# A change to a kernel

A Trainium2 kernel in raw Bass. Each change is traced through the code before it is run; then its result is given, and at the end why.

## The inputs

From the reference program:

~~~python
D_MODEL = 1024
BATCH = 1
SEQ = 512
DEPTH = 2
DEC_BATCH = 1
DEC_SEQ = 64
PAST_LEN = 256
CHUNK = 64
Q_BLOCK = 128
N_EVEN = (DEPTH + 1) // 2
N_ODD = DEPTH // 2
DEEP_ALPHA = (2.0 * DEPTH) ** 0.25
DEEP_BETA = (8.0 * DEPTH) ** -0.25
EPS = 1e-6
D_FF = 2816
GDN_H = 4
GDN_DK = 128
GDN_DV = 128
GDN_CONV = 4
GDN_QKV = GDN_H * (2 * GDN_DK + GDN_DV)
MLA_H = 4
MLA_NOPE = 128
MLA_ROPE = 64
MLA_V = 128
MLA_Q_LORA = 256
MLA_KV_LORA = 128
MLA_SCALE = (MLA_NOPE + MLA_ROPE) ** -0.5
ROPE_THETA = 10000.0
OFF_Z = GDN_QKV
OFF_B = OFF_Z + GDN_H * GDN_DV
OFF_A = OFF_B + GDN_H
OFF_QA = OFF_A + GDN_H
OFF_KVA = OFF_QA + MLA_Q_LORA
IN_COLS = OFF_KVA + MLA_KV_LORA + MLA_ROPE
MIX_OUT = GDN_H * GDN_DV + MLA_H * MLA_V
S5_M = 16
S5_G = D_MODEL // S5_M
S5_P = 64
kernel_name = 'hybrid_streaming_gdn_mla_s5'
~~~

The reference program's inputs, by name, type and shape:

~~~text
x_prompt: float32 [1, 512, 1024]
x_sample: float32 [1, 64, 1024]
c_prompt: float32 [1, 1024]
c_sample: float32 [1, 1024]
cache_mla_latent: float32 [1, 1, 256, 128]
cache_mla_krope: float32 [1, 1, 256, 64]
state_gdn: float32 [1, 1, 4, 128, 128]
state_gdn_conv: float32 [1, 1, 3, 1536]
state_s5_re: float32 [1, 1, 64, 64]
state_s5_im: float32 [1, 1, 64, 64]
w_ada: float32 [2, 1024, 9216]
b_ada: float32 [2, 9216]
ln_g: float32 [2, 3, 1024]
ln_b: float32 [2, 3, 1024]
w_ff_in: float32 [2, 2, 1024, 5632]
w_ff_out: float32 [2, 2, 2816, 1024]
w_mix_in: float32 [1, 1024, 2504]
gdn_conv_w: float32 [1, 4, 1536]
gdn_a_log: float32 [1, 4]
gdn_dt_bias: float32 [1, 4]
gdn_norm_w: float32 [1, 128]
mla_q_norm: float32 [1, 256]
mla_w_q_b: float32 [1, 256, 768]
mla_kv_norm: float32 [1, 128]
mla_w_kv_b: float32 [1, 128, 1024]
w_mix_out: float32 [1, 1024, 1024]
s5_lambda_re: float32 [1, 64, 64]
s5_lambda_im: float32 [1, 64, 64]
s5_log_dt: float32 [1, 64]
s5_b_re: float32 [1, 64, 64, 16]
s5_b_im: float32 [1, 64, 64, 16]
s5_c_re: float32 [1, 64, 16, 64]
s5_c_im: float32 [1, 64, 16, 64]
s5_d: float32 [1, 1024]
s5_w_glu: float32 [1, 1024, 1024]
s5_w_out: float32 [1, 1024, 1024]
~~~

## The kernel

This version passes the check below. Parts that the changes do not touch are left out, as marked.

~~~python
from contextlib import ExitStack
import numpy as np
import concourse.bass as bass
from concourse import mybir
F32 = mybir.dt.float32
F32R = mybir.dt.float32r
ALU = mybir.AluOpType
ACT = mybir.ActivationFunctionType
AX = mybir.AxisListType
P = 128
D = 1024
KD = D // P
SEQ, DEC = 512, 64
TOKENS = SEQ + DEC
HALF = TOKENS // 2
FT = 22
SEGS = ((0, 12), (12, 10))
HS = 12
# ... lines 19 to 21 left out
CH = 64
# ... lines 23 to 31 left out
HEADS = 4
SUB = 8
NC = TOKENS // SUB
NCP = SEQ // SUB
PAIRS = 32
CONV = 4
QT = 12
PADW = (CONV - 1) + SEQ + (CONV - 1) + DEC
# ... lines 40 to 56 left out
STREAM = (feed_forward_blocks(0) + (("mix_in", 10), ("mla", 2), ("mix_out", KD)) + feed_forward_blocks(1)
# ... lines 58 to 67 left out
class Chain:
    def __init__(self, eng, sem):
        self.eng, self.sem, self.n = eng, sem, 0
    def step(self, ins):
        self.n += 1
        ins.then_inc(self.sem, 1)
        self.eng.wait_ge(self.sem, self.n)
def trunk(nc, i, o):
    stack = ExitStack()
    sem = lambda name: stack.enter_context(nc.semaphore(name))
# ... lines 78 to 80 left out
    W0 = A0 + 2 * HS * TOKENS * 4
    E0 = W0 + 6 * BLOCK * 4
    TOP = 229344
    class Region:
        def __init__(self, at, end):
            self.at, self.end = at, end
        def __call__(self, name, shape, dt=F32):
            words = 1
            for s in shape[1:]:
                words *= s
            t = nc.alloc_sbuf_tensor_at(name, shape, dt, offset=self.at)
            self.at += -(-words * 4 // 32) * 32
            assert self.at <= self.end, (name, self.at, self.end)
            return t
# ... lines 95 to 104 left out
    ident = re("ident", [P, P])
# ... lines 106 to 115 left out
    E1 = re.at
# ... lines 117 to 121 left out
    uf = nc.alloc_sbuf_tensor_at("uf", [P, KD, TOKENS], F32, offset=A0)
# ... lines 123 to 137 left out
    ps = nc.alloc_psum_tensor("ps", [P, 8, 512], F32)
# ... lines 139 to 153 left out
    s_blk = sem("block_product_done")
# ... lines 155 to 159 left out
    s_hl = sem("hidden_ready")
# ... lines 161 to 174 left out
    s_out = sem("outputs_stored")
    first = {}
    n = 0
    for name, count in STREAM:
        first[name] = n
        n += count
    n_blocks = n
    done = lambda name: first[name] + dict(STREAM)[name]
# ... lines 183 to 219 left out
    def product(pe, name, b, tiles, kk, mov_hi, mov_lo, ready=None):
# ... lines 221 to 238 left out
    def head(pe, name, n):
# ... lines 240 to 253 left out
        for b in range(2):
# ... lines 255 to 258 left out
            mm.then_inc(s_blk, 1)
    def tail(pe, name, n, kk, mov_hi, mov_lo):
# ... lines 261 to 275 left out
        mm.then_inc(s_blk, 1)
        for k in range(kk):
            mm = half_step(pe, g + 1, 1, 1, kk, hi, lo, 1, k)
        mm.then_inc(s_blk, 1)
    def out_tensor(pe, name, n, kk, mov_hi, mov_lo, ready=None):
        for b in range(KD - 2):
            if b >= 2:
                pe.wait_ge(s_evac, first[name] + b - 1)
# ... lines 284 to 292 left out
    def ffn_tensor(pe, f):
        n_ln = (0, 2, 3, 5)[f]
        for s, (j0, n) in enumerate(SEGS):
# ... lines 296 to 301 left out
            hidden = lambda k: pe.wait_ge(s_hl, h0 + (n - 2 if k == 0 else n)) if k in (0, n - 2) else None
# ... lines 303 to 307 left out
    def ffn_scalar(act, f):
        for s, (j0, n) in enumerate(SEGS):
            g0 = first[f"in{f}{s}"]
            for b in range(n):
                split_hi(act, g0 + b + 2)
# ... lines 313 to 328 stand in the diff
                split_lo(dve, g0 + b + 2)
                dve.wait_ge(s_sg, h0 + b + 1)
                dve.tensor_tensor(halves(hf[:, b % 2, :]), pair(2 * (b % 2) + 1), halves(sg[:, b % 2, :]),
# ... lines 332 to 335 left out
                dve.tensor_tensor(h_lo[:, b, :], hf[:, b % 2, :], h_hi[:, b, :].bitcast(F32),
                                  ALU.subtract).then_inc(s_hl, 1)
# ... lines 338 to 343 stand in the diff
                    split_lo(dve, first[f"out{f}0"] + b + 2)
# ... lines 345 to 352 stand in the diff
                                        scalar=res_gate[:, site, b, st:st + 1], in1=x[:, b, lo:hi], op0=ALU.mult,
                                        op1=ALU.add)
    def residual(dve, name, site, b):
        dve.wait_ge(s_blk, first[name] + b + 1)
        residual_part(dve, site, b, 0, HALF, 0)
        residual_second_half(dve, site, b)
# ... lines 359 to 374 stand in the diff
        return t[:, k, a * HALF:a * HALF + HALF]
    def mean_tile(pe, k, a):
        return pe.matmul(pair(1)[:, a, :], mean_w[:, :], half(x, k, a), start=k == 0, stop=k == KD - 1)
    def late_mean(pe, n, a):
        if a == 0:
            pe.wait_ge(s_ra, 2 * n + 2)
        else:
            pe.wait_ge(s_evac, done(LN_NAMES[n]))
# ... lines 383 to 414 left out
    def u_scalar(act, n, a):
        act.wait_ge(s_sv, n + 1)
        if n == 4:
            act.wait_ge(s_blk, done("out21"))
        lo, hi = (0, HALF) if a == 0 else (HALF, SEQ)
        for k in range(KD):
# ... lines 421 to 424 left out
            if n != 4:
                wait_modulated(act, n, a, k)
                act.activation(half(u_hi, k, a), half(u_f32, k, a), ACT.Copy).then_inc(s_uhi, 1)
    def u_sample(dve, n, k):
        if n:
            dve.wait_ge(s_nrm, ln_count(n - 1, 1, k))
        dve.tensor_scalar(span(u_full(n)[:, k, :], 1), span(x[:, k, :], 1), u_scale[:, n, k, 1:2],
                          u_shift[:, n, k, 1:2], ALU.mult, ALU.add).then_inc(s_us, 1)
    def wait_modulated(eng, n, a=1, k=KD - 1):
        eng.wait_ge(s_uf, ln_count(n, a, k))
        if a:
            eng.wait_ge(s_us, KD * n + k + 1)
    nth = lambda n: n - (n > 4)
    def u_gpsimd(pool, n):
        for a in range(2):
            for k in range(KD):
                pool.wait_ge(s_uhi, ln_count(nth(n), a, k))
                pool.tensor_tensor(half(u_lo, k, a), half(u_f32, k, a), half(u_hi, k, a).bitcast(F32),
                                   ALU.subtract).then_inc(s_up, 1)
# ... lines 444 to 556 left out
        link = chains["dve"].step
# ... lines 558 to 714 left out
    def mix_in_vector(dve):
# ... lines 716 to 719 left out
        W = PADW - 3
        for b in range(6):
            split_lo(dve, g_in + b + 2)
            dve.wait_ge(s_evac, g_in + b + 1)
            for m_ in range(2):
# ... lines 725 to 727 left out
                for a in range(CONV):
                    wcol = cols[:, C_CONV + 4 * t + a:C_CONV + 4 * t + a + 1]
                    if a:
                        dve.wait_ge(s_conv, 4 * t + a)
                        ins = dve.scalar_tensor_tensor(out=ctmp[:, m_, 0:W], in0=xp[:, t, a:a + W],
                                                       scalar=wcol, in1=ctmp[:, m_, 0:W],
                                                       op0=ALU.mult, op1=ALU.add)
                    else:
                        ins = dve.tensor_scalar(ctmp[:, m_, 0:W], xp[:, t, 0:W], wcol, None, ALU.mult)
# ... lines 737 to 742 left out
    def norms_scalar(act):
        act.wait_ge(s_qkv, QT)
        act.wait_ge(s_evac, g_in + 10)
        step = lambda ins, n_: (ins.then_inc(s_ga, 1), act.wait_ge(s_ga, n_))
# ... lines 747 to 766 left out
    def norms_vector(dve):
# ... lines 768 to 791 left out
        for j in range(10):
            dve.wait_ge(s_rb, j + 1)
            spread = pair(1 + j % 3)
            if j < 8:
                ins = dve.tensor_tensor(halves(qkv[:, j, :]), halves(qkv[:, j, :]), spread, ALU.mult)
# ... lines 797 to 833 left out
    def bank(n_, rows_=P, width=P):
# ... lines 835 to 940 left out
    def gdn_vector(dve):
        link = chains["dve"].step
        mask = lambda m_, n_: masks[0:n_, m_:m_ + 1, 0:n_].broadcast_to([n_, HEADS, n_])
        def scaled(b, t0, n_):
# ... lines 945 to 953 left out
            for h in range(HEADS):
                ins = dve.tensor_scalar(pt[0:n_, 4 * b + h, 0:n_], bank(0, n_, n_)[:, h, :], col(1, h), 0.0,
# ... lines 956 to 962 left out
            for h in range(HEADS):
                dve.tensor_scalar(kp[0:n_, h, :], bank(3, n_)[:, h, :], col(2, h), None, ALU.mult)
                dve.tensor_scalar(kd[0:n_, 4 * b + h, :], bank(3, n_)[:, h, :], col(3, h), None, ALU.mult)
                ins = dve.tensor_scalar(vp[0:n_, h, :], bank(4, n_)[:, h, :], col(0, h), None, ALU.mult)
            ins.then_inc(s_kv[w], 1)
            dve.wait_ge(s_de[w], 2 * j + 2)
            for h in range(HEADS):
                ins = dve.scalar_tensor_tensor(out=dl[0:n_, h, 0:n_], in0=bank(1, n_, n_)[:, h, :], scalar=col(0, h),
# ... lines 971 to 978 left out
        def start(b, n_):
# ... lines 980 to 982 left out
            one = ident[0:n_, 0:n_].rearrange("p (a c) -> p a c", a=1).broadcast_to([n_, HEADS, n_])
# ... lines 984 to 1042 left out
    def scan_vector(dve):
        all_blocks_done(dve)
        dve.memset(st[:, 0, :, :], 0.0).then_inc(s_st, 1)
        for c in range(9):
# ... lines 1047 to 1050 left out
            rows_ = slice(r0, r0 + CH)
# ... lines 1052 to 1055 left out
            for h in range(HEADS):
                ins = dve.scalar_tensor_tensor(out=st[:, s, h, :], in0=st[:, s, h, :], scalar=ge[:, h, c:c + 1],
# ... lines 1058 to 1105 left out
    def onorm_vector(dve):
# ... lines 1107 to 1113 left out
        def low(h):
            dve.wait_ge(s_ru, 10 + h + 1)
            dve.wait_ge(s_oh, h + 1)
            dve.tensor_tensor(u_lo[:, h, :], og[:, h, :], u_hi[:, h, :].bitcast(F32), ALU.subtract).then_inc(s_ol, 1)
# ... lines 1118 to 1215 left out
    def mla_scalar(act):
# ... lines 1217 to 1236 left out
        for n in range(NU + 2):
# ... lines 1238 to 1244 left out
            if 1 <= n <= NU:
# ... lines 1246 to 1252 left out
                ins = act.activation(ppt[:, u % 2, 0:full, 0:nq], src[:, 0:full, 0:nq], ACT.Copy)
                if nk % P:
                    ins = act.activation(ppt[0:nk % P, u % 2, full, 0:nq], src[0:nk % P, full, 0:nq], ACT.Copy)
# ... lines 1256 to 1263 left out
    def mla_vector(dve):
        link = chains["dve"].step
# ... lines 1266 to 1270 left out
        dve.tensor_tensor(ck_lo[:, :], ckv[:, :], ck_hi[:, :].bitcast(F32), ALU.subtract).then_inc(s_cl, 1)
# ... lines 1272 to 1274 left out
        for j in range(2):
# ... lines 1276 to 1278 left out
            dve.tensor_tensor(qr[:, j, :], qr[:, j, :], rtmp[:, :], ALU.add).then_inc(s_kr, 1)
# ... lines 1280 to 1283 left out
        dve.tensor_tensor(kr[:, 0:TOKENS], kr[:, 0:TOKENS], rtmp[:, :], ALU.add).then_inc(s_kr, 1)
        for n in range(NU + 2):
# ... lines 1286 to 1300 left out
            if n >= 2 and n % 4 == 1:
# ... lines 1302 to 1304 left out
                dve.tensor_tensor(u_lo[:, 4:8, q0:q0 + nq],
                                  ps[:, 4 + gi % 2, 0:HEADS * nq].rearrange("p (h t) -> p h t", h=HEADS),
                                  u_hi[:, 4:8, q0:q0 + nq].bitcast(F32), ALU.subtract).then_inc(s_ol, 1)
# ... lines 1308 to 1333 left out
    def mix_vector(dve):
# ... lines 1335 to 1342 left out
        out_vector(dve, "mix_out", 1)
        dve.wait_ge(s_out, 96)
# ... lines 1345 to 1391 stand in the diff
    s_u3 = sem("s5_frames_copied")
    s_et = sem("s5_end_matrix_turned")
# ... lines 1394 to 1397 left out
    s_ei = sem("s5_end_input_read")
    s_h5 = sem("s5_lags_ready")
# ... lines 1400 to 1402 left out
    s_yo = sem("s5_frame_output_ready")
    s_x5 = sem("s5_states_ready")
# ... lines 1405 to 1411 stand in the diff
    s_gs = sem("glu_sigmoid_ready")
    s_gh = sem("glu_hi_ready")
# ... lines 1414 to 1431 stand in the diff
        if n >= 2:
            sp.wait_ge(s_yo, n - 1)
        for j in range(SUB):
            sp.dma_start(tz[n % 2][16 * j:16 * j + 16, :, :],
                         lag_rows[n, :, 16 * j:16 * j + P].rearrange("(g c) x -> c g x", g=8)).then_inc(s_tz[n % 2], 16)
    C1 = 6.28125
    C2 = float(2 * np.pi - C1)
    BIG = 12582912.0
    CLIP = 3.1415925
    def turns(eng, link, a, r):
        link(eng.tensor_scalar(r, a, float(1 / (2 * np.pi)), BIG, ALU.mult, ALU.add))
        link(eng.tensor_scalar(r, r, BIG, None, ALU.subtract))
    def without_turns(eng, link, a, r):
        link(eng.scalar_tensor_tensor(out=a, in0=r, scalar=-C1, in1=a, op0=ALU.mult, op1=ALU.add))
        link(eng.scalar_tensor_tensor(out=a, in0=r, scalar=-C2, in1=a, op0=ALU.mult, op1=ALU.add))
        link(eng.tensor_scalar(a, a, -CLIP, CLIP, ALU.max, ALU.min))
    def one(v):
        return v.rearrange("p (q j) -> p q j", j=1)
# ... lines 1450 to 1512 stand in the diff
        tt = lambda out, a, b, op: dve.tensor_tensor(out, a, b, op)
        W = SUB + 1
# ... lines 1515 to 1521 stand in the diff
            link(tt(th, li, dt, ALU.mult))
            turns(dve, link, th, t0)
            without_turns(dve, link, th, t0)
            link(tt(p3(ang, W), one(th).broadcast_to([P, PAIRS, W]), power_row(0, W), ALU.mult))
            link(tt(pw[:, 0, :, :], one(lrdt).broadcast_to([P, PAIRS, W]), power_row(0, W), ALU.mult))
            turns(dve, link, ang[:, :], rnd[:, :])
            without_turns(dve, link, ang[:, :], rnd[:, :])
            dve.tensor_copy(theta, p3(ang, W)[:, :, SUB]).then_inc(s_pv5, 1)
        def powers():
            dve.wait_ge(s_pa, 4)
# ... lines 1532 to 1539 stand in the diff
            link(tt(k1, li, li, ALU.mult))
            link(tt(den, den, k1, ALU.add))
            link(dve.reciprocal(den, den))
            link(dve.tensor_scalar(t0, ar, -1.0, None, ALU.add))
            link(tt(cr, t0, lr, ALU.mult))
            link(tt(k1, ai, li, ALU.mult))
            link(tt(cr, cr, k1, ALU.add))
            link(tt(cr, cr, den, ALU.mult))
            link(tt(ci, ai, lr, ALU.mult))
            link(tt(k1, t0, li, ALU.mult))
# ... lines 1550 to 1563 stand in the diff
            tt(k1, ai, h_im, ALU.mult)
            tt(ah[:, 1, :], ar, h_im, ALU.mult)
# ... lines 1566 to 1596 stand in the diff
            a3 = ang[:, :].rearrange("p (q j) -> p q j", j=SUB + 1)
            r3 = rnd[:, :].rearrange("p (q j) -> p q j", j=SUB + 1)
            act.activation(pw[:, 0, :, :], pw[:, 0, :, :], ACT.Exp)
# ... lines 1600 to 1631 stand in the diff
                                             bz[:, z, :, :].rearrange("p q c -> p (q c)"), 0.0, ALU.mult, ALU.add)
            link(ins)
            if n >= 2:
# ... lines 1635 to 1677 stand in the diff
            for m_ in range(2):
                k = 2 * b + m_
                dve.wait_ge(s_gs, k + 1)
                if m_ == 1:
                    dve.nop().then_inc(s_evac, 1)
# ... lines 1683 to 1685 left out
                tt(h_lo[:, k, :], hf[:, m_, :], glu_hi(k).bitcast(F32), ALU.subtract).then_inc(s_gl, 1)
# ... lines 1687 to 1689 left out
        out_vector(dve, "s5_out", 4)
        dve.wait_ge(s_out, 16 * STORES)
    def glu_hi(k):
# ... lines 1693 to 1700 stand in the diff
        def end_matrix_copy(n):
            act.wait_ge(s_et, n + 1)
            if n >= 2:
                act.wait_ge(s_e5, n - 1)
            act.activation(eb[:, n % 2, :, :, :].rearrange("p z q c -> p z (q c)"), ps[:, 2:4, :],
                           ACT.Copy).then_inc(s_eb, 1)
        def lag_copy(n):
            if n:
                act.wait_ge(s_hs, 16 * n)
            act.activation(hst[:, LAG0:LAG0 + P], ps[:, 0, 4 * NC:4 * NC + P], ACT.Copy).then_inc(s_hc, 1)
        def frames_copy(n):
            act.wait_ge(s_t3, n + 1)
            if n >= 2:
                act.wait_ge(s_t2, n - 1)
            for a in range(2):
                ins = act.activation(u3[0:NC, n % 2, :, 64 * a:64 * a + 64].rearrange("p g (s m) -> p g s m", m=16),
                                     ps[0:NC, a, :].rearrange("p (s g m) -> p g s m", s=4, g=8), ACT.Copy)
            ins.then_inc(s_u3, 1)
        def regrouped_copy(n):
            act.wait_ge(s_t2, n + 1)
            act.wait_ge(s_h5, n + 1)
            if n >= 2:
                act.wait_ge(s_yo, n - 1)
            act.activation(u2[:, n % 2, :, :].rearrange("p (a g) c -> p a (g c)", a=2), ps[:, 0:2, 0:4 * NC],
                           ACT.Copy).then_inc(s_u2, 1)
        def output_copy(u):
            act.wait_ge(s_t4, u + 1)
            if u >= 2:
                act.wait_ge(s_y5, u - 1)
            for a in range(2):
                ins = act.activation(
                    y3[0:NC, u % 2, :, :].rearrange("p t (q a m) -> p t q a m", a=2, m=16)[:, :, :, a, :],
                    ps[0:NC, 4 + a, :].rearrange("p (q t m) -> p t q m", q=4, t=SUB), ACT.Copy)
# ... lines 1734 to 1756 stand in the diff
        g0 = first["glu"]
        for b in range(4):
            act.wait_ge(s_blk, g0 + b + 1)
            for m_ in range(2):
                if b >= 1:
                    act.wait_ge(s_gl, 2 * b + m_ - 1)
                ins = act.activation(halves(sg[:, m_, :]), pair(2 * (b % 2) + m_), ACT.Sigmoid)
                ins.then_inc(s_gs, 1)
            act.wait_ge(s_gs, 2 * b + 2)
            split_hi(act, g0 + b + 2)
# ... lines 1767 to 1773 stand in the diff
                for q in range(4):
# ... lines 1775 to 1786 stand in the diff
            if n >= 1:
                pe.wait_ge(s_hc, n)
            for j in range(SUB):
                m = pe.transpose(ps[0:NC, j // 4, (j % 4) * P:(j % 4) * P + P],
                                 uf[:, n, :].rearrange("p (c s) -> p s c", s=SUB)[:, SUB - 1 - j, :], ident[:, :])
            m.then_inc(s_t3, 1)
        def regroup(n):
            pe.wait_ge(s_u3, n + 1)
            for g in range(8):
                m = pe.transpose(ps[:, g // 4, (g % 4) * NC:(g % 4) * NC + NC], u3[0:NC, n % 2, g, :],
                                 ident[0:NC, 0:NC])
            m.then_inc(s_t2, 1)
# ... lines 1799 to 1808 left out
        def frame_output(n):
            r = n % 2
            pe.wait_ge(s_tz[r], 16 * SUB * (n // 2 + 1))
# ... lines 1812 to 1817 left out
        def state_output(u):
            r = u % 2
            pe.wait_ge(s_x5, u + 1)
            for q in range(4):
                for z in range(2):
                    for h in range(2):
                        rows_ = slice(64 * h, 64 * h + 64)
                        m = pe.matmul(ps[0:NC, 4 + h, q * P:q * P + P], xx[rows_, r, z, q, 0:NC],
                                      wm[u % 3][rows_, z, q, 1:SUB + 1, :].rearrange("p j c -> p (j c)"),
                                      start=False, stop=q == 3 and z == 1)
            m.then_inc(s_t4, 1)
# ... lines 1829 to 1835 stand in the diff
            m.then_inc(s_y5, 1)
        pe.wait_ge(s_evac, first["glu"])
# ... lines 1838 to 1855 stand in the diff
        for b in range(1, 4):
            product(pe, "glu", b, 2, KD, u_hi, u_lo)
# ... lines 1858 to 1862 left out
    chains = {}
# ... lines 1864 to 1910 left out
        s5_scalar(act)
        ffn_scalar(act, 3)
# ... lines 1913 to 1918 stand in the diff
            split_lo(dve, b)
        for k in range(KD):
# ... lines 1921 to 1982 left out
def returned(r):
# ... lines 1984 to 1987 left out
    s5 = {s: [r["s5_" + s][:, z, :].T.reshape(1, 1, 64, 64) for z in range(2)] for s in "ps"}
    return (y[None, :SEQ], y[None, SEQ:], lat[None, None, :SEQ], kr[None, None, :SEQ], gdn["p"], conv["p"],
            *s5["p"], lat[None, None, SEQ:], kr[None, None, SEQ:], gdn["s"], conv["s"], *s5["s"])
def shape_constants():
# ... lines 1992 to 2007 left out
    ang = (pos[None, :] * inv[:, None]).astype(float32)
# ... lines 2009 to 2014 left out
    steps = np.tile(np.concatenate([arange(9), arange(7, -1, -1), arange(NCP), arange(DEC // SUB)]).astype(float32),
# ... lines 2016 to 2053 left out
~~~

## The check

Each version is built for the chip and then run in the instruction-level simulator with its race detector on. The run must end, and the outputs must be finite and agree with the reference within bounds. A version can fail by a data race, a semaphore race, a deadlock, NaN or inf, wrong values, a read of memory that it has not written, or a refusal by the build. The simulator fills memory that was never written with NaN and refuses most reads of bytes that still belong to an earlier tile. The race detector takes semaphore waits and drains, with what follows from them, as order. Queue order serves between TensorE's matmuls and transposes, except in the row-tile case below; on another engine it does not order a compute instruction's write after an earlier compute instruction's read, whatever the distance. It also counts as data races, when nothing orders them, two engines on one PSUM bank and 32-partition quadrant, reads included; two matmuls from different row tiles of one tiling mode into one bank and quadrant; and two Pool instructions in which different Q7 cores both read or both write the same 16 partitions, the cores being counted from each operand's start partition. A wait on an engine's compute instruction covers its earlier compute instructions. Most reads of SBUF or PSUM bytes last written under another tensor's name are refused, padding included.

## Change 1, to the kernel above

~~~diff
--- before.py
+++ after.py
@@ -313,16 +313,15 @@
                 act.wait_ge(s_blk, g0 + b + 1)
                 act.activation(halves(sg[:, b % 2, :]), pair(2 * (b % 2)), ACT.Silu).then_inc(s_sg, 1)
             g1 = first[f"out{f}{s}"]
-            stages = s5_parameter_stages_scalar(act) if (f, s) == (2, 1) else {}
+            stages = s5_parameter_stages_scalar(act)[f"out{f}{s}"] if f == 2 else {}
             for b in range(KD if s == 0 else KD - 2):
                 split_hi(act, g1 + b + 2)
                 if b in stages:
                     stages[b]()
-        if f == 2:
-            stages[KD - 2]()
         ln_scalar(act, f"out{f}1", (0, 2, 3, 5)[f])
     def ffn_vector(dve, f):
         site = (0, 2, 3, 5)[f]
+        stages = s5_parameter_stages_vector(dve) if f == 2 else {}
         for s, (j0, n) in enumerate(SEGS):
             g0, h0 = first[f"in{f}{s}"], FT * f + j0
             for b in range(n):
@@ -338,6 +337,8 @@
                 dve.wait_ge(s_hl, h0 + b + 1)
                 if (f, s) in ADA_IN:
                     ada_unit(dve, ADA_IN[f, s], b // 2, b % 2)
+                if (f, s) == (2, 1):
+                    stages["in21"][b]()
             if s == 0:
                 gate_vector(dve, site)
                 for b in range(KD):
@@ -345,8 +346,9 @@
                     residual(dve, f"out{f}0", site, b)
                     if f == 0:
                         ada_unit(dve, SEGS[0][1], b // 2, b % 2)
-        out_vector(dve, f"out{f}1", site)
-    s5_link = []
+                    if f == 2 and b in stages["out20"]:
+                        stages["out20"][b]()
+        out_vector(dve, f"out{f}1", site, stages.get("out21", {}))
     def residual_part(dve, site, b, lo, hi, st):
         a = lo // HALF
         return dve.scalar_tensor_tensor(out=x[:, b, lo:hi], in0=pair(2 * (b % 2))[:, a, lo - a * HALF:hi - a * HALF],
@@ -359,16 +361,12 @@
     def residual_second_half(dve, site, b):
         residual_part(dve, site, b, HALF, SEQ, 0)
         residual_part(dve, site, b, SEQ, TOKENS, 1).then_inc(s_evac, 1)
-    def out_vector(dve, name, n):
+    def out_vector(dve, name, n, stages={}):
         g1 = first[name]
-        stages = ()
-        if name == "out21":
-            link, stages = s5_parameter_stages_vector(dve)
-            s5_link.append(link)
         for b in range(KD - 2):
             split_lo(dve, g1 + b + 2)
             residual(dve, name, n, b)
-            if b < len(stages):
+            if b in stages:
                 stages[b]()
         ln_vector(dve, name, n)
     def half(t, k, a):
@@ -1345,47 +1343,57 @@
     rp = Region(U0, A0)
     rot = rp("rot", [P, 2, PAIRS, NC])
     rho = rp("rho", [P, PAIRS, NC])
-    pw = rp("pw", [P, 2, PAIRS, SUB + 1])
-    bb = rp("bb", [P, 2, PAIRS, 16])
-    steps = rp("steps", [P, 17 + NC])
+    bp = rp("bp", [P, 2, PAIRS, 32])
     S_SLOT = (first["glu"] + 2) % NS
     u3 = nc.alloc_sbuf_tensor_at("u3", [P, 2, 8, P], F32, offset=W0 + S_SLOT * BLOCK * 4)
     y3 = nc.alloc_sbuf_tensor_at("y3", [P, 2, SUB, P], F32, offset=W0 + (NS + S_SLOT) * BLOCK * 4)
     SQ0 = A0 + SEGS[1][1] * TOKENS * 4
     u2 = Region(A0 + KD * TOKENS * 4, SQ0)("u2", [P, 2, 8, NC])
     rq = Region(A0 + HS * TOKENS * 4, SQ0 + HS * TOKENS * 4)
-    bp = rq("bp", [P, 2, PAIRS, 32])
     eb = rq("eb", [P, 2, 2, 4, P])
-    tz = [rq("tz0", [P, 8, P]), Region(SQ0, SQ0 + 2 * TOKENS * 4)("tz1", [P, 8, P])]
-    d_skip = rq("d_skip", [P, KD])
-    rs = Region(E1, TOP)
+    tz = [rq(f"tz{n}", [P, 8, P]) for n in range(2)]
+    ta, tb = (rq(n, [P, 4, NC]) for n in ("ta", "tb"))
+    rl = Region(SQ0 + HS * TOKENS * 4, W0)
+    bz, zz = (rl(n, [P, 2, 4, NC]) for n in ("bz", "zz"))
+    rs = Region(E1, E1 + 4 * TOKENS * 4)
     be = rs("be", [P, 2, 2, 4, P])
-    WM0 = rs.at
-    wm = [rs(f"wm{n}", [P, 2, 4, SUB + 1, 16]) for n in range(2)]
-    wm.append(Region(SQ0 + HS * TOKENS * 4, W0)("wm2", [P, 2, 4, SUB + 1, 16]))
-    c_par = rs("c_par", [P, 2, PAIRS, 16])
-    xx = rs("xx", [P, 2, 2, 4, NC + 1])
-    ta, tb = (rs(n, [P, 4 * P]) for n in ("ta", "tb"))
-    pa, pb = (rs(n, [P, 4 * 9 * 16]) for n in ("pa", "pb"))
-    bz = rs("bz", [P, 2, 4, NC])
-    zz = rs("zz", [P, 2, 4, NC])
-    par = rs("par", [P, 5, PAIRS])
-    sc = rs("sc", [P, 9, PAIRS])
-    ah = rs("ah", [P, 2, PAIRS])
-    fin = rs("fin", [P, 2, 2, PAIRS])
+    rz = Region(E1 + 4 * TOKENS * 4, TOP)
+    par = rz("par", [P, 5, PAIRS])
+    sc = rz("sc", [P, 9, PAIRS])
+    ah = rz("ah", [P, 2, PAIRS])
+    steps = rz("steps", [P, 17 + NC])
+    d_skip = rz("d_skip", [P, KD])
+    d_diag = rz("d_diag", [P, KD, 16])
+    bb = rz("bb", [P, 2, PAIRS, 16])
+    MAT = 2 * 4 * (SUB + 1) * 16 * 4
+    WM1 = rz.at
+    pw = rz("pw", [P, 2, PAIRS, SUB + 1])
+    c_par = rz("c_par", [P, 2, PAIRS, 16])
+    pa, pb = (rz(n, [P, 4 * 9 * 16]) for n in ("pa", "pb"))
+    WM0 = rz.at
+    wm_new = rz("wm_new", [P, 2, 4, SUB + 1, 16])
+    WM2 = rz.at
+    rz.at += MAT
+    be_new = nc.alloc_sbuf_tensor_at("be_new", [P, 2, 4, P], F32, offset=WM2)
+    wm = [nc.alloc_sbuf_tensor_at(f"wm{n}", [P, 2, 4, SUB + 1, 16], F32, offset=at) for n, at in enumerate((WM0, WM1, WM2))]
+    xx = rz("xx", [P, 2, 2, 4, NC + 1])
+    fin = rz("fin", [P, 2, 2, PAIRS])
     LAG0 = (SUB - 1) * 16
-    hst = rs("hst", [P, LAG0 + P])
+    hst = rz("hst", [P, LAG0 + P])
     b_par = nc.alloc_sbuf_tensor_at("b_par", [P, 2, PAIRS, 16], F32, offset=WM0)
-    ang = nc.alloc_sbuf_tensor_at("ang", [P, PAIRS * (SUB + 1)], F32, offset=WM0 + 4608)
-    rnd = nc.alloc_sbuf_tensor_at("rnd", [P, PAIRS * (SUB + 1)], F32, offset=WM0 + 4608 + 1152)
+    ang = nc.alloc_sbuf_tensor_at("ang", [P, PAIRS * (SUB + 1)], F32, offset=WM2)
+    rnd = nc.alloc_sbuf_tensor_at("rnd", [P, PAIRS * (SUB + 1)], F32, offset=WM2 + 1152)
     lag_rows = nc.dram_tensor("lag_rows", [KD, P, LAG0 + P], F32, kind="Internal").ap()
+    end_matrices = nc.dram_tensor("end_matrices", [KD, P, 2, 4, P], F32, kind="Internal").ap()
+    output_matrices = nc.dram_tensor("output_matrices", [KD, P, 2, 4, SUB + 1, 16], F32, kind="Internal").ap()
     s_par = sem("s5_parameters_loaded")
-    s_par2 = sem("s5_skip_loaded")
     s_pa = sem("s5_parameter_scalar")
     s_pv5 = sem("s5_parameter_vector")
-    s_pq = sem("s5_turning_angles_ready")
-    s_pool = sem("gpsimd_step")
     s_be = sem("s5_end_matrix_ready")
+    s_bs = sem("s5_end_matrix_stored")
+    s_bl = [sem(f"s5_end_matrix_loaded_{n}") for n in range(2)]
+    s_ws = sem("s5_output_matrix_stored")
+    s_wl = [sem(f"s5_output_matrix_loaded_{n}") for n in range(3)]
     s_bp = sem("s5_input_pairs_ready")
     s_w5 = sem("s5_output_matrix_ready")
     s_t3 = sem("s5_frames_turned")
@@ -1405,7 +1413,6 @@
     s_t4 = sem("s5_state_output_ready")
     s_y3 = sem("s5_state_output_copied")
     s_y5 = sem("s5_output_ready")
-    s_ys5 = sem("s5_output_summed")
     s_yg = sem("s5_gelu_ready")
     s_yh = sem("s5_gelu_hi_ready")
     s_yl = sem("s5_gelu_parts_ready")
@@ -1414,18 +1421,34 @@
     s_gl = sem("glu_ready")
     s_s5v = sem("s5_vector_step")
     def s5_sync(sp):
+        sp.wait_ge(s_bs, 16 * KD)
+        for n in range(2):
+            end_matrix_load(sp, n)
+        sp.wait_ge(s_ws, 16 * KD)
+        for n in range(3):
+            output_matrix_load(sp, n)
         glu = lambda b: i["w_glu"][b, :, :]
         g0 = first["glu"]
         for b in range(4):
             if b == 2:
                 for n in range(KD):
-                    s5_frame_matrix_load(sp, n)
+                    if n >= 2:
+                        sp.wait_ge(s_et, n - 1)
+                        end_matrix_load(sp, n)
+                    if n >= 3:
+                        sp.wait_ge(s_t4, n - 2)
+                        output_matrix_load(sp, n)
+                    frame_matrix_load(sp, n)
                 sp.wait_ge(s_y5, KD)
             g = g0 + b
             sp.wait_ge(s_blk, g - NS + 1)
             sp.dma_start(w_raw[:, g % NS, 0:WIDTH[g]], glu(b)).then_inc(s_raw[g % NS], 16)
         stream_load(sp, "s5_out", lambda b: i["w_s5_out"][b, :, :])
-    def s5_frame_matrix_load(sp, n):
+    def end_matrix_load(sp, n):
+        sp.dma_start(be[:, n % 2, :, :, :], end_matrices[n, :, :, :, :]).then_inc(s_bl[n % 2], 16)
+    def output_matrix_load(sp, n):
+        sp.dma_start(wm[n % 3][:, :, :, :, :], output_matrices[n, :, :, :, :, :]).then_inc(s_wl[n % 3], 16)
+    def frame_matrix_load(sp, n):
         sp.wait_ge(s_hc, n + 1)
         sp.dma_start(lag_rows[n, :, :], hst[:, :]).then_inc(s_hs, 16)
         sp.wait_ge(s_hs, 16 * (n + 1))
@@ -1450,63 +1473,20 @@
     def power_row(a, w):
         return steps[:, a:a + w].rearrange("p (q j) -> p q j", q=1).broadcast_to([P, PAIRS, w])
     def s5_gpsimd(pool):
-        link = Chain(pool, s_pool).step
-        tt = lambda out, a, b, op: pool.tensor_tensor(out, a, b, op)
         pool.wait_ge(s_ada_t, 4 * ADA_UNITS)
-        pool.wait_ge(s_hl, 3 * FT)
-        pool.wait_ge(s_blk, first["out21"])
         for dst, src in ((par[:, :, :], i["s5_par"]), (steps[:, :], i["steps"]), (b_par[:, :, :, :], i["s5_b"]),
-                         (c_par[:, :, :, :], i["s5_c"])):
+                         (c_par[:, :, :, :], i["s5_c"]), (d_skip[:, :], i["s5_d"])):
             pool.dma_start(dst, src).then_inc(s_par, 16)
-        pool.memset(hst[:, 0:LAG0], 0.0)
-        pool.wait_ge(s_pv5, 1)
-        link(tt(rot[:, 1, :, :], one(par[:, 2, :]).broadcast_to([P, PAIRS, NC]), power_row(17, NC), ALU.mult))
-        turns(pool, link, rot[:, 1, :, :], rot[:, 0, :, :])
-        for c in (C1, C2):
-            link(pool.tensor_scalar(rho[:, :, :], rot[:, 0, :, :], -c, None, ALU.mult))
-            link(tt(rot[:, 1, :, :], rot[:, 1, :, :], rho[:, :, :], ALU.add))
-        pool.tensor_scalar(rot[:, 1, :, :], rot[:, 1, :, :], -CLIP, CLIP, ALU.max, ALU.min).then_inc(s_pq, 1)
-        pool.wait_ge(s_pv5, 2)
-        link(pool.tensor_copy(rho[:, :, :], one(sc[:, 8, :]).broadcast_to([P, PAIRS, NC])))
-        pool.memset(rho[:, :, 0:1], 0.0)
-        link(pool.memset(rho[:, :, NCP:NCP + 1], 0.0))
-        link(pool.tensor_scalar(c_par[:, 1, :, :], c_par[:, 1, :, :], -1.0, None, ALU.mult))
-        def output_matrix(n):
-            m, q = wm[n % 3], slice(4 * n, 4 * n + 4)
-            if n == 2:
-                wait_modulated(pool, 4)
-            if n >= 3:
-                pool.wait_ge(s_t4, n - 2)
-            pr, pi = (pw[:, z, q, :].rearrange("p q (j b) -> p q j b", b=1).broadcast_to([P, 4, SUB + 1, 16])
-                      for z in range(2))
-            mr, mi = (c_par[:, z, q, :].rearrange("p q (b c) -> p q b c", b=1).broadcast_to([P, 4, SUB + 1, 16])
-                      for z in range(2))
-            t_a, t_b = (t[:, :].rearrange("p (q j c) -> p q j c", q=4, j=SUB + 1) for t in (pa, pb))
-            d = [m[:, z, :, :, :] for z in range(2)]
-            tt(d[0], pr, mr, ALU.mult)
-            tt(t_a, pi, mi, ALU.mult)
-            tt(d[1], pr, mi, ALU.mult)
-            link(tt(t_b, pi, mr, ALU.mult))
-            tt(d[0], d[0], t_a, ALU.add)
-            tt(d[1], d[1], t_b, ALU.subtract).then_inc(s_w5, 1)
+        for n in range(KD):
+            pool.wait_ge(s_be, n + 1)
+            pool.dma_start(end_matrices[n, :, :, :, :], be_new[:, :, :, :]).then_inc(s_bs, 16)
             pool.wait_ge(s_w5, n + 1)
-        pool.wait_ge(s_pv5, 3)
-        output_matrix(0)
-        pool.wait_ge(s_blk, done("out21"))
-        pool.dma_start(d_skip[:, :], i["s5_d"]).then_inc(s_par2, 16)
-        link(pool.memset(bp[:, :, :, :], 0.0))
-        for z in range(2):
-            for h in range(2):
-                rows_ = slice(64 * h, 64 * h + 64)
-                pool.tensor_copy(bp[rows_, z, :, 16 * h:16 * h + 16], bb[rows_, z, :, :]).then_inc(s_bp, 1)
-                pool.wait_ge(s_bp, 2 * z + h + 1)
-        for n in range(1, KD):
-            output_matrix(n)
+            pool.dma_start(output_matrices[n, :, :, :, :, :], wm_new[:, :, :, :, :]).then_inc(s_ws, 16)
         pool.wait_ge(s_x5, KD)
         for n, k in enumerate(("s5_p", "s5_s")):
             pool.dma_start(o[k], fin[:, n, :, :]).then_inc(s_out, 16)
     def s5_parameter_stages_vector(dve):
-        link = Chain(dve, s_s5v).step
+        link = chains["s5"].step
         lr, li = par[:, 0, :], par[:, 1, :]
         theta = par[:, 2, :]
         dt, lrdt, th, k1, cr, ci, den, t0, radius = (sc[:, n, :] for n in range(9))
@@ -1515,7 +1495,7 @@
         p3 = lambda t, w: t[:, 0:PAIRS * w].rearrange("p (q j) -> p q j", j=w)
         def one_frame():
             dve.wait_ge(s_ada_t, 4 * ADA_UNITS)
-            dve.wait_ge(s_par, 16 * 4)
+            dve.wait_ge(s_par, 16 * 5)
             dve.wait_ge(s_pa, 1)
             link(dve.tensor_scalar(lr, lr, -1e-4, None, ALU.min))
             link(tt(lrdt, lr, dt, ALU.mult))
@@ -1532,8 +1512,7 @@
             dve.wait_ge(s_pv5, 1)
             link(tt(pw[:, 1, :, :], pw[:, 1, :, :], pw[:, 0, :, :], ALU.mult))
             link(dve.tensor_copy(radius, pw[:, 0, :, SUB]))
-            tt(pw[:, 0, :, :], pw[:, 0, :, :], p3(rnd, W), ALU.mult).then_inc(s_pv5, 1)
-            dve.wait_ge(s_pv5, 2)
+            link(tt(pw[:, 0, :, :], pw[:, 0, :, :], p3(rnd, W), ALU.mult))
         def input_matrix():
             ar, ai = pw[:, 0, :, 1], pw[:, 1, :, 1]
             link(tt(den, lr, lr, ALU.mult))
@@ -1550,14 +1529,13 @@
             link(tt(ci, ci, k1, ALU.subtract))
             link(tt(ci, ci, den, ALU.mult))
             crb, cib = (one(v).broadcast_to([P, PAIRS, 16]) for v in (cr, ci))
-            tq, tr = (t[:, 0:PAIRS * 16].rearrange("p (q c) -> p q c", c=16) for t in (ta, tb))
+            tq, tr = (t[:, 0:PAIRS * 16].rearrange("p (q c) -> p q c", c=16) for t in (pa, pb))
             tt(bb[:, 0, :, :], b_par[:, 0, :, :], crb, ALU.mult)
             tt(tq, b_par[:, 1, :, :], cib, ALU.mult)
             tt(bb[:, 1, :, :], b_par[:, 1, :, :], crb, ALU.mult)
             link(tt(tr, b_par[:, 0, :, :], cib, ALU.mult))
             tt(bb[:, 0, :, :], bb[:, 0, :, :], tq, ALU.subtract)
-            tt(bb[:, 1, :, :], bb[:, 1, :, :], tr, ALU.add).then_inc(s_pv5, 1)
-            dve.wait_ge(s_pv5, 3)
+            link(tt(bb[:, 1, :, :], bb[:, 1, :, :], tr, ALU.add))
         def last_states():
             ar, ai, h_re, h_im = pw[:, 0, :, SUB], pw[:, 1, :, SUB], par[:, 3, :], par[:, 4, :]
             tt(ah[:, 0, :], ar, h_re, ALU.mult)
@@ -1566,31 +1544,58 @@
             link(tt(t0, ai, h_re, ALU.mult))
             tt(ah[:, 0, :], ah[:, 0, :], k1, ALU.subtract)
             link(tt(ah[:, 1, :], ah[:, 1, :], t0, ALU.add))
-        return link, (one_frame, powers, input_matrix, lambda: end_matrix(dve, link, 0), last_states,
-                      lambda: end_matrix(dve, link, 1))
-    def end_matrix(dve, link, n):
-        tt = lambda out, a, b, op: dve.tensor_tensor(out, a, b, op)
-        r, q = n % 2, slice(4 * n, 4 * n + 4)
-        if n >= 2:
-            dve.wait_ge(s_et, n - 1)
-        pr, pi = (pw[:, z, q, 0:SUB].rearrange("p q (j b) -> p q j b", b=1).broadcast_to([P, 4, SUB, 16])
-                  for z in range(2))
-        mr, mi = (bb[:, z, q, :].rearrange("p q (b c) -> p q b c", b=1).broadcast_to([P, 4, SUB, 16])
-                  for z in range(2))
-        t_a, t_b = (t[:, :].rearrange("p (q j c) -> p q j c", q=4, j=SUB) for t in (ta, tb))
-        d = [be[:, r, z, :, :].rearrange("p q (j c) -> p q j c", c=16) for z in range(2)]
-        tt(d[0], pr, mr, ALU.mult)
-        tt(t_a, pi, mi, ALU.mult)
-        tt(d[1], pr, mi, ALU.mult)
-        link(tt(t_b, pi, mr, ALU.mult))
-        tt(d[0], d[0], t_a, ALU.subtract)
-        tt(d[1], d[1], t_b, ALU.add).then_inc(s_be, 1)
-        dve.wait_ge(s_be, n + 1)
+            link(dve.tensor_scalar(c_par[:, 1, :, :], c_par[:, 1, :, :], -1.0, None, ALU.mult))
+            dve.memset(hst[:, 0:LAG0], 0.0)
+            link(dve.tensor_reduce(sc[:, 3, 0:16], ident[:, :].rearrange("p (g m) -> p m g", g=8), AX.X, ALU.add))
+            tt(d_diag[:, :, :], sc[:, 3, 0:16].rearrange("p (k m) -> p k m", k=1).broadcast_to([P, KD, 16]),
+               d_skip[:, :].rearrange("p (k m) -> p k m", m=1).broadcast_to([P, KD, 16]), ALU.mult)
+        def outer(n, w, m, first_op, second_op, d, ready):
+            q = slice(4 * n, 4 * n + 4)
+            pr, pi = (pw[:, z, q, 0:w].rearrange("p q (j b) -> p q j b", b=1).broadcast_to([P, 4, w, 16])
+                      for z in range(2))
+            mr, mi = (m[:, z, q, :].rearrange("p q (b c) -> p q b c", b=1).broadcast_to([P, 4, w, 16])
+                      for z in range(2))
+            t_a, t_b = (t[:, 0:64 * w].rearrange("p (q j c) -> p q j c", q=4, j=w) for t in (pa, pb))
+            tt(d[0], pr, mr, ALU.mult)
+            tt(t_a, pi, mi, ALU.mult)
+            tt(d[1], pr, mi, ALU.mult)
+            link(tt(t_b, pi, mr, ALU.mult))
+            tt(d[0], d[0], t_a, first_op)
+            tt(d[1], d[1], t_b, second_op).then_inc(ready, 1)
+            dve.wait_ge(ready, n + 1)
+        def end_matrix(n):
+            if n:
+                dve.wait_ge(s_bs, 16 * n)
+            outer(n, SUB, bb, ALU.subtract, ALU.add,
+                  [be_new[:, z, :, :].rearrange("p q (j c) -> p q j c", c=16) for z in range(2)], s_be)
+        def output_matrix(n):
+            if n:
+                dve.wait_ge(s_ws, 16 * n)
+            outer(n, SUB + 1, c_par, ALU.add, ALU.subtract, [wm_new[:, z, :, :, :] for z in range(2)], s_w5)
+        def turning_angles():
+            dve.memset(bp[:, :, :, :], 0.0).then_inc(s_pv5, 1)
+            link(tt(rot[:, 1, :, :], one(theta).broadcast_to([P, PAIRS, NC]), power_row(17, NC), ALU.mult))
+        def turning_turns():
+            turns(dve, link, rot[:, 1, :, :], rot[:, 0, :, :])
+        def turning_reduced():
+            without_turns(dve, link, rot[:, 1, :, :], rot[:, 0, :, :])
+            dve.nop().then_inc(s_pv5, 1)
+        def decay():
+            link(dve.tensor_copy(rho[:, :, :], one(radius).broadcast_to([P, PAIRS, NC])))
+            dve.memset(rho[:, :, 0:1], 0.0)
+            link(dve.memset(rho[:, :, NCP:NCP + 1], 0.0))
+        def matrix(n):
+            return (end_matrix if n % 2 == 0 else output_matrix)(n // 2)
+        return {"out20": {1: one_frame, 2: powers, 3: input_matrix, 4: last_states, 5: lambda: matrix(0),
+                          6: lambda: matrix(1), 7: lambda: matrix(2)},
+                "in21": {b: (lambda ns: lambda: [matrix(n) for n in ns])(ns)
+                         for b, ns in enumerate(((3,), (4, 5), (6,), (7,), (8, 9), (10,), (11,), (12, 13), (14,), (15,)))},
+                "out21": {0: turning_angles, 1: turning_turns, 2: turning_reduced, 3: decay}}
     def s5_parameter_stages_scalar(act):
         step = lambda ins, n_: (ins.then_inc(s_pa, 1), act.wait_ge(s_pa, n_))
         def time_step():
             act.wait_ge(s_ada_t, 4 * ADA_UNITS)
-            act.wait_ge(s_par, 16 * 4)
+            act.wait_ge(s_par, 16 * 5)
             step(act.activation(sc[:, 0, :], par[:, 2, :], ACT.Exp), 1)
         def powers():
             act.wait_ge(s_pv5, 1)
@@ -1600,32 +1605,35 @@
             step(act.activation(pw[:, 1, :, :], a3, ACT.Sin), 2)
             step(act.activation(r3, a3, ACT.Abs), 3)
             step(act.activation(r3, r3, ACT.Sin, scale=-1.0, bias=cols[:, C_HPI:C_HPI + 1]), 4)
+        def input_pairs():
+            act.wait_ge(s_pv5, 2)
+            for z in range(2):
+                for h in range(2):
+                    rows_ = slice(64 * h, 64 * h + 64)
+                    act.activation(bp[rows_, z, :, 16 * h:16 * h + 16], bb[rows_, z, :, :], ACT.Copy).then_inc(s_bp, 1)
         def frame():
-            act.wait_ge(s_pq, 1)
+            act.wait_ge(s_pv5, 3)
             step(act.activation(rot[:, 0, :, :], rot[:, 1, :, :], ACT.Abs), 5)
             act.activation(rot[:, 1, :, :], rot[:, 1, :, :], ACT.Sin)
             step(act.activation(rot[:, 0, :, :], rot[:, 0, :, :], ACT.Sin, scale=-1.0,
                                 bias=cols[:, C_HPI:C_HPI + 1]), 6)
-        return {0: time_step, 1: powers, KD - 2: frame}
+        return {"out20": {1: time_step, 2: powers}, "out21": {1: input_pairs, 5: frame}}
     def s5_vector(dve):
-        link = s5_link[0]
+        link = chains["s5"].step
         tt = lambda out, a, b, op: dve.tensor_tensor(out, a, b, op)
         def states(n):
             r, q = n % 2, slice(4 * n, 4 * n + 4)
             co, si = rot[:, 0, q, :], rot[:, 1, q, :]
-            t_a, t_b = (t[:, 0:4 * NC].rearrange("p (q c) -> p q c", q=4) for t in (ta, tb))
             e_re, e_im = (ps[:, 2 + z, 0:4 * NC].rearrange("p (q c) -> p q c", q=4) for z in range(2))
             dve.wait_ge(s_e5, n + 1)
             tt(bz[:, 0, :, :], e_re, co, ALU.mult)
-            tt(t_a, e_im, si, ALU.mult)
+            tt(ta[:, :, :], e_im, si, ALU.mult)
             tt(bz[:, 1, :, :], e_im, co, ALU.mult)
-            tt(t_b, e_re, si, ALU.mult).then_inc(s_ei, 1)
+            tt(tb[:, :, :], e_re, si, ALU.mult).then_inc(s_ei, 1)
             dve.wait_ge(s_ei, n + 1)
-            tt(bz[:, 0, :, :], bz[:, 0, :, :], t_a, ALU.add)
-            link(tt(bz[:, 1, :, :], bz[:, 1, :, :], t_b, ALU.subtract))
-            for z in range(2):
-                ins = tt(bz[:, z, :, NCP], bz[:, z, :, NCP], ah[:, z, q], ALU.add)
-            link(ins)
+            tt(bz[:, 0, :, :], bz[:, 0, :, :], ta[:, :, :], ALU.add)
+            link(tt(bz[:, 1, :, :], bz[:, 1, :, :], tb[:, :, :], ALU.subtract))
+            link(tt(bz[:, :, :, NCP], bz[:, :, :, NCP], ah[:, :, q], ALU.add))
             for z in range(2):
                 ins = dve.tensor_tensor_scan(zz[:, z, :, :].rearrange("p q c -> p (q c)"),
                                              rho[:, q, :].rearrange("p q c -> p (q c)"),
@@ -1635,43 +1643,24 @@
                 dve.wait_ge(s_t4, n - 1)
             x_re, x_im = (xx[:, r, z, :, 1:NC + 1] for z in range(2))
             tt(x_re, zz[:, 0, :, :], co, ALU.mult)
-            tt(t_a, zz[:, 1, :, :], si, ALU.mult)
+            tt(ta[:, :, :], zz[:, 1, :, :], si, ALU.mult)
             tt(x_im, zz[:, 1, :, :], co, ALU.mult)
-            link(tt(t_b, zz[:, 0, :, :], si, ALU.mult))
-            tt(x_re, x_re, t_a, ALU.subtract)
-            link(tt(x_im, x_im, t_b, ALU.add))
-            for z in range(2):
-                dve.tensor_copy(fin[:, 0, z, q], xx[:, r, z, :, NCP])
-                ins = dve.tensor_copy(fin[:, 1, z, q], xx[:, r, z, :, NC])
-            link(ins)
-            dve.memset(xx[:, r, :, :, 0:1], 0.0)
-            for z in range(2):
-                ins = dve.tensor_copy(xx[:, r, z, :, NCP], par[:, 3 + z, q])
-            ins.then_inc(s_x5, 1)
+            link(tt(tb[:, :, :], zz[:, 0, :, :], si, ALU.mult))
+            tt(x_re, x_re, ta[:, :, :], ALU.subtract)
+            link(tt(x_im, x_im, tb[:, :, :], ALU.add))
+            dve.tensor_copy(fin[:, 0, :, q], xx[:, r, :, :, NCP])
+            link(dve.tensor_copy(fin[:, 1, :, q], xx[:, r, :, :, NC]))
+            dve.tensor_copy(xx[:, r, :, :, NCP], par[:, 3:5, q]).then_inc(s_x5, 1)
             dve.wait_ge(s_x5, n + 1)
-        def skip(n):
-            dve.wait_ge(s_y5, n + 1)
-            u = uf[:, n, :].rearrange("p (c a s) -> p a s c", a=2, s=SUB // 2)
-            y = ps[:, 6:8, 0:4 * NC].rearrange("p a (s c) -> p a s c", s=SUB // 2)
-            dve.scalar_tensor_tensor(out=u, in0=u, scalar=d_skip[:, n:n + 1], in1=y, op0=ALU.mult,
-                                     op1=ALU.add).then_inc(s_ys5, 1)
         def low(k):
             dve.wait_ge(s_yh, k + 1)
             tt(u_lo[:, k, :], uf[:, k, :], u_hi[:, k, :].bitcast(F32), ALU.subtract).then_inc(s_yl, 1)
+        link(dve.memset(xx[:, :, :, :, 0:1], 0.0))
         dve.wait_ge(s_pa, 6)
         for n in range(KD):
             states(n)
-            if n + 2 < KD:
-                end_matrix(dve, link, n + 2)
-            if n == 1:
-                dve.wait_ge(s_par2, 16)
-            if n >= 1:
-                skip(n - 1)
-        dve.wait_ge(s_w5, KD)
-        for k in range(4):
-            low(k)
-        skip(KD - 1)
-        for k in range(4, KD):
+        dve.wait_ge(s_h5, KD)
+        for k in range(KD):
             low(k)
         g0 = first["glu"]
         for b in range(4):
@@ -1693,8 +1682,10 @@
         return h_hi[:, 8 + k, :] if k < 4 else h_lo[:, 4 + k, :]
     def s5_scalar(act):
         def gelu(u):
-            act.wait_ge(s_ys5, u + 1)
-            act.activation(uf[:, u, :], uf[:, u, :], ACT.Gelu_apprx_tanh).then_inc(s_yg, 1)
+            act.wait_ge(s_y5, u + 1)
+            act.activation(uf[:, u, :].rearrange("p (c a s) -> p a s c", a=2, s=SUB // 2),
+                           ps[:, 6:8, 0:4 * NC].rearrange("p a (s c) -> p a s c", s=SUB // 2),
+                           ACT.Gelu_apprx_tanh).then_inc(s_yg, 1)
         def high(k):
             act.wait_ge(s_yg, k + 1)
             act.activation(u_hi[:, k, :], uf[:, k, :], ACT.Copy).then_inc(s_yh, 1)
@@ -1734,23 +1725,25 @@
             ins.then_inc(s_y3, 1)
         end_matrix_copy(0)
         frames_copy(0)
+        regrouped_copy(0)
+        lag_copy(0)
+        frames_copy(1)
         for n in range(KD):
-            regrouped_copy(n)
-            lag_copy(n)
             if n >= 1:
                 output_copy(n - 1)
             if n + 1 < KD:
-                frames_copy(n + 1)
+                regrouped_copy(n + 1)
+                lag_copy(n + 1)
                 end_matrix_copy(n + 1)
-            if n >= 2:
-                gelu(n - 2)
+            if n >= 1:
+                gelu(n - 1)
+            if n + 2 < KD:
+                frames_copy(n + 2)
         act.wait_ge(s_x5, KD)
-        for k in range(4):
+        for k in range(3):
             high(k)
         output_copy(KD - 1)
-        gelu(KD - 2)
-        act.wait_ge(s_w5, KD)
-        for k in range(4, KD - 1):
+        for k in range(3, KD - 1):
             high(k)
         gelu(KD - 1)
         high(KD - 1)
@@ -1767,7 +1760,7 @@
         out_scalar(act, "s5_out", 4)
     def s5_tensor(pe):
         def end_matrix_turn(n):
-            pe.wait_ge(s_be, n + 1)
+            pe.wait_ge(s_bl[n % 2], 16 * (n // 2 + 1))
             if n >= 1:
                 pe.wait_ge(s_ei, n)
             for z in range(2):
@@ -1775,12 +1768,13 @@
                     m = pe.transpose(ps[:, 2 + z, q * P:q * P + P], be[:, n % 2, z, q, :], ident[:, :])
             m.then_inc(s_et, 1)
         def lags(n):
-            pe.wait_ge(s_w5, n + 1)
+            pe.wait_ge(s_wl[n % 3], 16 * (n // 3 + 1))
             for q in range(4):
-                for z in range(2):
-                    m = pe.matmul(ps[32 * q:32 * q + 32, 0, 4 * NC:4 * NC + P], bp[:, z, 4 * n + q, :],
-                                  wm[n % 3][:, z, q, 0:SUB, :].rearrange("p j c -> p (j c)"),
-                                  start=z == 0, stop=z == 1)
+                out = ps[32 * q:32 * q + 32, 0, 4 * NC:4 * NC + P]
+                powers_of = [wm[n % 3][:, z, q, 0:SUB, :].rearrange("p j c -> p (j c)") for z in range(2)]
+                pe.matmul(out, bp[:, 0, 4 * n + q, :], powers_of[0], start=True, stop=False)
+                pe.matmul(out[:, 0:16], ident[:, 32 * q:32 * q + 32], d_diag[:, n, :], start=False, stop=False)
+                m = pe.matmul(out, bp[:, 1, 4 * n + q, :], powers_of[1], start=False, stop=True)
             m.then_inc(s_h5, 1)
         def frames_turn(n):
             wait_modulated(pe, 4, 1, n)
@@ -1829,7 +1823,7 @@
         def output_turn(u):
             pe.wait_ge(s_y3, u + 1)
             if u >= 1:
-                pe.wait_ge(s_ys5, u)
+                pe.wait_ge(s_yg, u)
             for s in range(SUB):
                 m = pe.transpose(ps[:, 6 + s // 4, (s % 4) * NC:(s % 4) * NC + NC], y3[0:NC, u % 2, s, :],
                                  ident[0:NC, 0:NC])
@@ -1838,18 +1832,22 @@
         end_matrix_turn(0)
         frames_turn(0)
         pe.wait_ge(s_bp, 4)
+        regroup(0)
+        lags(0)
+        frames_turn(1)
         for n in range(KD):
-            regroup(n)
-            lags(n)
             end_inputs(n)
             if n >= 1:
                 state_output(n - 1)
             if n + 1 < KD:
-                frames_turn(n + 1)
+                regroup(n + 1)
+                lags(n + 1)
                 end_matrix_turn(n + 1)
             if n >= 1:
                 output_turn(n - 1)
             frame_output(n)
+            if n + 2 < KD:
+                frames_turn(n + 2)
         state_output(KD - 1)
         output_turn(KD - 1)
         product(pe, "glu", 0, 2, KD, u_hi, u_lo, lambda k: pe.wait_ge(s_yl, k + 1))
@@ -1913,6 +1911,7 @@
     @block.vector
     def _(dve):
         chains["dve"] = Chain(dve, s_dve)
+        chains["s5"] = Chain(dve, s_s5v)
         ada_vector_first(dve)
         scale_vector(dve, 0)
         for b in range(2):
~~~

### Trace

1. Hunks in order.
- `ffn_scalar`/`ffn_vector`/`out_vector`: S5 stages move to out20, in21 and out21.
- Layout: `bp` goes to U0, `ta, tb, tz` to `rq`, `bz, zz` to `rl`, `be` alone at E1, the rest to `rz`. There are two DRAM tensors and semaphores `s_bs, s_bl, s_ws, s_wl`.
- `s5_sync`: loads of `be` and `wm`.
- `s5_gpsimd`: five loads, then stores only.
- Vector stages: all matrices, angles and decay, plus `d_diag`.
- `s5_vector`: merged copies; `skip` is gone.
- `s5_scalar`: gelu reads PSUM banks 6-7; new copy order.
- `s5_tensor`: a third matmul in `lags`; `frames_turn` two ahead.
- `chains["s5"]`.

2. Space. `rz` after E1+9216: par 640, sc 1152, ah 256, steps 384, d_skip 32, d_diag 512, bb 4096, pw 2304, c_par 4096, pa and pb 4608, wm_new 4608, MAT 4608, xx 4672, fin 512, hst 960, which is 33440. With the 9216 that is 42656; the old `rs` needed 43008 up to the same TOP. `be` is 8192 of 9216. `rq` is 8192+8192+2304=18688 of 23040. `rl` is 4608, exactly SQ0+27648 to W0. U0 holds 18432+9216+8192=35840; the old total was 34432 and the end A0 is not printed against U0, but two [8,576] f32 tensors (`u_hi`, `u_lo`) would give 36864.

3. Aliases. WM0 holds `b_par`, then `wm_new`, then `wm0`. `b_par` is last read in `input_matrix`, ended by `link`; `wm_new` is first written later. WM2 holds `ang` (1152), `rnd`, then `be_new` (4096), then `wm2`; the last `rnd` read is linked in `powers`. WM1 covers `pw` and part of `c_par`. Are `wm` loads early? They follow `sp.wait_ge(s_ws, 16 * KD)`, reached only when `output_matrix(7)` was stored, hence after the last read of `pw`, `c_par`, `wm_new`; `s_bs` 128 covers `be_new`. Each alias is rewritten under its own name before it is read.

4. Does `be` land on FFN scratch at E1? `end_matrix(7)` is matrix 14, run at in21 b=8, so `s_bs` can reach 128 before b=9 uses its scratch. The placement of `hf`/`sg` is left out, but 9216 bytes fits them. The SP queue must first get past its out21 weight loads. Their generic loop is unseen; the printed form, `sp.wait_ge(s_blk, g - NS + 1)`, would need out21 products. Those products follow `s_hl` of the whole segment through `hidden`, hence the last scratch read. No fault is shown on the printed lines.

5. Stores. DVE: end 0, out 0, end 1 waits `s_bs` 16, out 1 waits `s_ws` 16. Pool alternates `s_be` and `s_w5` in the same order. Middle: end 4 waits 64, the fourth store's full count. Last: out 7 waits `s_ws` 112. One transfer per semaphore is in flight, so 16n means landed. The five loads share `s_par`, but every wait is for all 80.

6. Stage tables. out20 runs matrices 0,1,2 at b=5,6,7; in21 has ten entries covering 3 to 15. Each runs once.

7. Deadlock in out20? DVE at b=1 waits `s_pa` 1; ACT gives it after `split_hi(g1+3)`. PE blocks 0 and 1 need no evacuation from out20, block 2 needs only residual 0, already done. At b=2 ACT waits `s_pv5` 1 from `one_frame`. The new early wait on `s_ada_t` would hang if an ada unit belonged to in21; `ADA_IN` is left out, so that stays unproved.

8. out21. `turning_angles` writes `bp` and `rot` over u space after residual 0, whose `s_blk` wait puts it behind every in21 product. The memset makes `s_pv5` 2, the nop 3; the nop follows a linked wait, so its early completion is harmless. ACT copies `bb` at 2 and takes sines at 3; `s_pa` goes 1-4 then 5, 6. DVE waits 6 before `states`.

9. `d_diag`. `sc[:, 3, 0:16]` is k1's row; its last read precedes the `link` on `ah[:, 1, :]`. The reduce over g gives 1 at m = p % 16, so `d_diag[p,n,m]` is d at the diagonal. The identity slice moves rows 32q.. to the output quadrant, columns 0:16 being lag 0. This is D·u inside the kernel. First matmul `start=True` sets the bits of columns 288..415; the next two add. Full-K tiles go in queue order. PE reaches `d_diag` and SP reaches the zeroed `hst` part through `s_w5`, `s_ws` and the loads.

10. Banks 0-1. `frames_turn(1)` waits `s_hc` 1, after `regrouped_copy(0)` and `lag_copy(0)`. In trip 3 `regroup(4)` waits `s_u3` 5, given by `frames_copy(4)` in ACT's trip 2; `lags(4)` follows; `frames_turn(5)` waits `s_hc` 5. In the last trips nothing beyond 7 is issued. No overlap of ACT and PE remains.

11. Cycle of SP, PE, ACT. `lags(n+1)` in trip n needs load n+1, behind `frame_matrix_load(n)`: it wants `s_hc` n+1 (trip n-1), `s_yo` n-1 (trip n-2); then `s_t4` n-1 (trip n-1). For n=2: `s_t4` 1, from trip 1. All earlier. `wm[n % 3]` is overwritten after `state_output(n-3)`, its last reader; `be` after `s_et`.

12. Banks 6-7. `output_turn(u)` waits `s_yg` u; gelu(u-1) waits `s_y5` u and sits in trip u after copies PE has already served. Trip 7 gives gelu(6); the tail does 7. Both gelu operands are [128,2,4,72]; ScalarE reads PSUM and writes SBUF. `uf[u]` was read by PE before `s_t3`, which ACT waited for.

13. `states`. Merged operands are [128,2,4] on both sides. Column 0 of `xx` is zeroed once; writes cover 1..72, so it stays zero. The memset view [2,2,4,1] is evenly stepped by 73. `fin` is linked before column 64 is overwritten.

14. Tail. `high(k)` overwrites `rot` after `s_x5` 8; `low(k)` overwrites `rho` and `bp` after `s_h5` 8, so after the last `lags`. `glu_hi(4)` touches `tb` only after the glu product.

15. Weighing. No fault follows from the printed lines. The riskiest new access is the `be` load at E1, closed by SP's earlier weight waits rather than by `s_bs`; next is the earlier `s_ada_t` wait. A pass is forecast, with a race or hang there as what remains.

Verdict before the run: it passes the check (chance of passing: 75 in 100).

### Result

The version passed the check. It also gave the right result on a Trainium2 chip.

## Why change 1 passed

A near version failed with a data race:

~~~text
RaceCondition: Single-core race (core 0)
WRITE(hf_72) without proper synchronization with prior op READ(fin_155) that updates outputs_stored to 112, but this WRITE only waited on outputs_stored >= 96. The prior op is SDMA packets on SWDGE queue 0 (qPoolDynamic) engines 0,1,2,3,4,5,6,7,8,9,10,11,12,13,14,15 (#97 on engine 0).
Prior Instruction I-967 :  PL DMACopy wait:S[s5_states_ready]>=8 out=[dt.float32@out_s5_p_set:[[64, 128], [1, 64]]] in=[dt.float32@fin_155_set:[[128, 128], [1, 64]]] queue=qPoolDynamic mode=Copy oob_is_err=True cce_op=AluOpType.bypass single_packet=False ant_dge_precooked=False  update:S[outputs_stored]+=16
[cut]
~~~

From that version to this one:

~~~diff
--- before.py
+++ after.py
@@ -1358,5 +1358,4 @@
     rs = Region(E1, E1 + 4 * TOKENS * 4)
     be = rs("be", [P, 2, 2, 4, P])
-    fin = rs("fin", [P, 2, 2, PAIRS])
     rz = Region(E1 + 4 * TOKENS * 4, TOP)
     par = rz("par", [P, 5, PAIRS])
@@ -1379,4 +1378,5 @@
     wm = [nc.alloc_sbuf_tensor_at(f"wm{n}", [P, 2, 4, SUB + 1, 16], F32, offset=at) for n, at in enumerate((WM0, WM1, WM2))]
     xx = rz("xx", [P, 2, 2, 4, NC + 1])
+    fin = rz("fin", [P, 2, 2, PAIRS])
     LAG0 = (SUB - 1) * 16
     hst = rz("hst", [P, LAG0 + P])
~~~

Storing the final states is where the near version broke. Pool issues `pool.dma_start(o[k], fin[:, n, :, :])` after `s_x5` 8, and GLU follows on the other engines without waiting for it: DVE waits for `s_out` 96 in `mix_vector` and next only for `16 * STORES`, after `s5_out`. So `fin` must lie where nothing later writes. `fin = rz("fin", [P, 2, 2, PAIRS])` does that: it begins at E1+41184, beyond the 9216 bytes of scratch at E1.

The near version had `fin = rs("fin", [P, 2, 2, PAIRS])` behind `be`, at E1+8192 to E1+8704. Its message names the DMA read of `fin_155` that takes `outputs_stored` to 112, and a write of `hf_72` that waited only for 96. The write is likely GLU's refill of `hf`; that line and the address of `hf` are left out, but the message shows the overlap. The rule comes from the message, and the DMA skill page agrees: the completion semaphore shows that a DMA is finished. In the kernel before the change `fin` lay 41536 bytes above E1, equally clear. `be` may stay in the scratch: its last reads are PE transposes that precede the GLU product on the same queue. Harm from the near version on a chip: not run.

The trace in hindsight. The forecast was right, but the deciding risk was not reached. Step 1 placed `be` "alone at E1", and step 2 gave it 8192 of 9216 bytes and counted `fin` in `rz`, which is the protection, without naming it. Step 13 checked `fin` only inside `states`; step 14 listed the tail's overwrites but left out the Pool stores and GLU's `hf`. Recounted sums (33440, 42656, 43008, 35840, 18688, 4608) hold. Step 4 rested on left-out weight-load lines and scratch addresses, step 7 on `ADA_IN`, step 14 on unseen addresses of `u_hi`, `u_lo` and `h_lo`. The pass settles the doubts about the `be` load and `s_ada_t` for this build; the chip run gave the right result too.

To carry over. When a change re-lays buffers over scratch, check for each buffer that a late DMA store reads whether a later phase writes those bytes again, and whether that writer is ordered after that store's completion.
